# A change to a kernel

A Trainium2 kernel in Tile for eight cores. Each change is traced through the code before it is run; then its result is given, and at the end why.

## The inputs

From the reference program:

~~~python
D_MODEL = 2048
BATCH = 1
SEQ = 256
DEPTH = 2
CTX_LEN = 256
GRID_W = 64
EPS = 1e-6
SHORT_CONV = 3
A_DK = 128
A_DV = 128
A_HEADS = D_MODEL // 128
A_QK = A_HEADS * A_DK
A_WIDTH = A_HEADS * A_DV
DN_CHUNK = 64
B_WIDTH = D_MODEL
C_WIDTH = D_MODEL
C_GROUPS = D_MODEL // 128
C_CHUNK = 128
D_WIDTH = D_MODEL
D_GROUPS = 4
D_GW = D_WIDTH // D_GROUPS
POOL_RADII = (1, 2, 4, 8)
N_EVEN = (DEPTH + 1) // 2
N_ODD = DEPTH // 2
QKV_W = 2 * A_QK + A_WIDTH
EVEN_SPLITS = (QKV_W, QKV_W + A_WIDTH, QKV_W + A_WIDTH + 4 * A_HEADS,
               QKV_W + A_WIDTH + 4 * A_HEADS + B_WIDTH,
               QKV_W + A_WIDTH + 4 * A_HEADS + 2 * B_WIDTH,
               QKV_W + A_WIDTH + 4 * A_HEADS + 3 * B_WIDTH)
EVEN_COLS = QKV_W + A_WIDTH + 4 * A_HEADS + 4 * B_WIDTH
ODD_SPLITS = (2 * C_WIDTH, 3 * C_WIDTH, 3 * C_WIDTH + D_WIDTH)
ODD_COLS = 3 * C_WIDTH + 2 * D_WIDTH
kernel_name = 'hybrid_deltanet_shortconv_chunkmlp_pool_prefix_dit'
~~~

The reference program's inputs, by name, type and shape, before any split over the cores:

~~~text
x: bfloat16 [1, 256, 2048]
c: bfloat16 [1, 2048]
ctx: bfloat16 [1, 256, 2048]
c_ctx: bfloat16 [2048]
ada_w: bfloat16 [2, 2048, 6144]
ada_b: bfloat16 [2, 6144]
norm_w: bfloat16 [2, 2048]
e_w_in: bfloat16 [1, 2048, 16448]
e_conv_qkv: bfloat16 [1, 3, 6144]
e_a_log: bfloat16 [1, 2, 16]
e_dt_bias: bfloat16 [1, 2, 16]
e_head_norm: bfloat16 [1, 128]
e_conv_b: bfloat16 [1, 3, 2048]
e_w_out: bfloat16 [1, 4096, 2048]
o_w_in: bfloat16 [1, 2048, 10240]
o_ln_w: bfloat16 [1, 2048]
o_ln_b: bfloat16 [1, 2048]
o_w_s: bfloat16 [1, 16, 128, 128]
o_b_s: bfloat16 [1, 16, 128]
o_pool_w: bfloat16 [1, 4, 512, 512]
o_pool_scale: bfloat16 [1, 2048]
o_w_out: bfloat16 [1, 4096, 2048]
final_norm_w: bfloat16 [2048]
~~~

## The kernel

This version passes the check below. Parts that the changes do not touch are left out, as marked.

~~~python
import numpy as np
import ml_dtypes
import concourse.bass as bass
from concourse import mybir
BF = mybir.dt.bfloat16
F32 = mybir.dt.float32
ALU = mybir.AluOpType
ACT = mybir.ActivationFunctionType
AX = mybir.AxisListType
EPS = 1e-6
G8 = [list(range(8))]
RADII = (1, 2, 4, 8)
# ... lines 13 to 28 left out
def make_consts():
# ... lines 30 to 32 left out
    same = half[:, None] == half[None, :]
# ... lines 34 to 44 left out
    for par in (0, 1):
        fwd = (half == par)[:, None]
        ok = np.where(fwd, i >= j, i <= j)
        m.append(np.where(ok, 0.0, -1e30))
    c["mneg"] = np.concatenate([m[0], m[0], m[1], m[1]], axis=1)
    for b in (1, 2, 4, 8, 16, 32):
        off = (j // (2 * b) == i // (2 * b)) & (j // b != i // b)
        c["lv%d" % b] = -2.0 * off
    c["ones"] = np.ones((128, 128))
    return c
def kernel(tc, ins, outs):
    nc = tc.nc
    V, A, P, T = nc.vector, nc.scalar, nc.gpsimd, nc.tensor
    import contextlib
    es = contextlib.ExitStack()
    with es:
        sb = es.enter_context(tc.tile_pool(name="sb", bufs=1))
        pp = es.enter_context(tc.tile_pool(name="pp", bufs=1, space=bass.MemoryType.PSUM))
        gd = contextlib.ExitStack()
        pre = contextlib.ExitStack()
        cur = [sb]
        def tl(shape, dt, name, tag=None, bufs=1, pool=None):
# ... lines 67 to 73 stand in the diff
            return cur[0].tile(shape, dt, name=tag, tag=tag, bufs=bufs)
        mh = tl([128, 1], F32, "mh")
        V.memset(mh[:], -0.5)
        def rpow(ap):
            P.tensor_tensor(ap, ap, mh[0:ap.shape[0], :].to_broadcast(list(ap.shape)), ALU.pow)
        ebias = tl([128, 3], F32, "ebias")
        for i_, e_ in enumerate((4 * EPS, 512 * EPS, EPS)):
            V.memset(ebias[:, i_:i_ + 1], e_)
        def rsq(out, src, scale, bi):
            A.activation(out, src, ACT.Ln, scale=scale, bias=ebias[:, bi:bi + 1])
            A.activation(out, out, ACT.Exp, scale=-0.5)
# ... lines 85 to 88 left out
        def after(a, b, sync=True):
            cls = mybir.DependencyClass.Sync if sync else mybir.DependencyClass.NoSync
            tc.add_manual_dep(a.ins, b.ins.name, mybir.DependencyInfo(cls, mybir.DependencyReason.DATA), reason="load order")
        def bulk(out, in_):
# ... lines 93 to 97 left out
            bulkq.append(i_)
# ... lines 99 to 103 left out
        ada0 = [w8("ada0_%d" % t) for t in range(2)]
        cm = make_consts()
        names = list(cm)
        off, n = {}, 0
        for k_ in names:
            off[k_] = (n, cm[k_].shape[1])
            n += cm[k_].shape[1]
        nf = off["id64"][0] + 64
# ... lines 112 to 114 left out
        dma2(out=vr0[0:16, :], in_=ins["c"][0].rearrange("(t p) -> t p", p=128))
        dma2(out=vr0[16:32, :], in_=ins["c_ctx"].rearrange("(t p) -> t p", p=128))
        dma(out=cb[:, 0:nf], in_=cd[:, 0:nf])
        for l in (0, 1):
            dma2(out=vr0[32 + 6 * l:38 + 6 * l, :], in_=ins["ada_b"][l].rearrange("(t q) -> t q", t=3)[:, bass.ds(own_a, 256)].rearrange("t (h p) -> t h p", p=128))
        dma2(out=vr0[44:48, :], in_=ins["norm_w"].rearrange("l (h p) -> (l h) p", p=128))
        for t in (0, 1):
            for hf in (0, 1):
                dma(out=ada0[t][:, hf * 8:hf * 8 + 8, :], in_=ada_v[0][:, hf * 8:hf * 8 + 8, bass.ds(own + 2048 * t, 256)])
        xo_ = tl([64, 2048], BF, "xown", "XT", 2)
        xsp = [tl([128, 2, 2048], BF, "xs%d" % i, "G8", 2) for i in range(2)]
        xs = [xsp[i // 2][:, i % 2, :] for i in range(4)]
        for i in range(4):
            src = ins["x"][0] if i < 2 else ins["ctx"][0]
            dma(out=xs[i], in_=src[(i % 2) * 128:(i % 2) * 128 + 128, :])
        dma(out=xo_[0:32, :], in_=ins["x"][0][bass.ds(pid * 32, 32), :])
        dma(out=xo_[32:64, :], in_=ins["ctx"][0][bass.ds(pid * 32, 32), :])
        cf = tl([128, nf], F32, "cf")
        P.tensor_copy(cf[:], cb[:, 0:nf])
        def C(name):
            o, ww = off[name]
            return cb[:, o:o + ww]
        def CF(name):
            o, ww = off[name]
            return cf[:, o:o + ww]
# ... lines 140 to 164 left out
        W = {}
        def load_w(name, src, coff, ncol=256, pieces=2):
            t_ = w8("w_" + name) if ncol == 256 else tl([128, 16, ncol], BF, "w_" + name)
# ... lines 168 to 179 left out
        def transpose_rows(src, name, pool=None):
            pt = ps("m", dt=BF)
# ... lines 182 to 186 left out
        cur[0] = pre.enter_context(tc.tile_pool(name="pre", bufs=1))
# ... lines 188 to 213 left out
        with tc.collective(replica_groups=G8, shared_outs=[mods[:]], sems=1) as cc:
            inc = cc.remote_dma_broadcast_einops(mods[:], pay0[:].rearrange("p a b -> p (a b)"), remote_sem=cc.sems[0], repeat="R p f -> S p R f")
# ... lines 216 to 221 left out
        for hf in (0, 1):
# ... lines 223 to 225 left out
        for nm in ("v", "q", "cg", "hb", "bg", "zb", "za"):
# ... lines 227 to 247 left out
        for k in range(16):
            pt = ps("m", dt=BF) if k % 3 else ps("acc", 2, BF)
            for i in range(4):
                T.transpose(pt[:, i * 128:i * 128 + 128], xs[i][:, k * 128:k * 128 + 128], C("ident"))
            for s_ in (0, 1):
                o_ = hT[k][:, s_ * 256:s_ * 256 + 256]
                if s_ == 0 or k % 8 == 3:
                    V.tensor_scalar(o_, pt[:, s_ * 256:s_ * 256 + 256], md[:, k, s_:s_ + 1], md[:, k, 2 + s_:3 + s_], ALU.mult, ALU.add)
                else:
                    A.activation(o_, pt[:, s_ * 256:s_ * 256 + 256], ACT.Identity, scale=md[:, k, s_:s_ + 1], bias=md[:, k, 2 + s_:3 + s_])
        h32 = tl([128, 16, 64], F32, "h32")
        for q in (0, 1):
            pt = ps("m")
            for kk in range(8):
                T.transpose(pt[:, kk * 64:kk * 64 + 64], x32[:, (q * 8 + kk) * 128:(q * 8 + kk) * 128 + 128], CF("ident")[0:64, 0:64])
            hv = h32[:, q * 8:q * 8 + 8, :].rearrange("p k (s t) -> p k s t", s=2)
            V.tensor_tensor(hv, pt[:].rearrange("p (k s t) -> p k s t", k=8, s=2), md[:, q * 8:q * 8 + 8, 0:2].unsqueeze(3).to_broadcast([128, 8, 2, 32]), ALU.mult)
            P.tensor_tensor(hv, hv, md[:, q * 8:q * 8 + 8, 2:4].unsqueeze(3).to_broadcast([128, 8, 2, 32]), ALU.add)
        wab32 = tl([128, 16, 64], F32, "wab32")
        P.tensor_copy(wab32[:], wab[:])
        v1 = transpose_rows(vr1, "v1", sb)
        pab = ps("m")
        for k in range(16):
            T.matmul(pab[0:64, 0:64], lhsT=wab32[:, k, :], rhs=h32[:, k, :], start=(k == 0), stop=(k == 15))
        pay_ab = tl([128, 64], F32, "pay_ab", pool=sb)
        V.memset(pay_ab[:], 0.0)
        V.tensor_scalar(pay_ab[0:64, :], pab[0:64, 0:64], v1[0:64, 27:28], None, ALU.add)
        def gather(src, shape, dt, name, tag=None, bufs=1):
            g = sb.tile([128, 8] + shape, dt, name=name, tag=tag or name, bufs=bufs)
            nd = "abc"[:len(shape)]
            pat = "R p %s -> S p R %s" % (" ".join(nd), " ".join(nd))
            with tc.collective(replica_groups=G8, shared_outs=[g[:]], sems=1) as cc:
                inc_ = cc.remote_dma_broadcast_einops(g[:], src, remote_sem=cc.sems[0], repeat=pat)
                cc.wait_inc(cc.sems[0], inc_, acquire=[g[:]])
            return g
        AB = gather(pay_ab[:], [64], F32, "AB")
        dbg("hT", hTa[:])
        pre.close()
        cur[0] = gd.enter_context(tc.tile_pool(name="gd", bufs=1, reuse_waits="tile"))
        def inproj(wt, cols, ntok, tag="acc", bufs=2):
            p_ = ps(tag, bufs)
            m_ = cols.stop - cols.start
            for k in range(16):
                T.matmul(p_[0:m_, 0:ntok], lhsT=wt[:, k, cols], rhs=hT[k][:, 0:ntok], start=(k == 0), stop=(k == 15))
            return p_
        def conv3(src, ntok, taps, tag, eng=V):
            acc = w([128, ntok], F32, tag)
            A.activation(acc[:], src[:, 0:ntok], ACT.Copy, scale=taps[1])
            segs = [(0, 4, 64)] + ([(256, 1, 256)] if ntok == 512 else [])
            for o_, r_, l_ in segs:
                sv = src[:, o_:o_ + r_ * l_].rearrange("p (r l) -> p r l", r=r_)
                av = acc[:, o_:o_ + r_ * l_].rearrange("p (r l) -> p r l", r=r_)
                eng.scalar_tensor_tensor(av[:, :, 1:], sv[:, :, :-1], taps[0], av[:, :, 1:], ALU.mult, ALU.add)
                eng.scalar_tensor_tensor(av[:, :, :-1], sv[:, :, 1:], taps[2], av[:, :, :-1], ALU.mult, ALU.add)
            return acc
        def silu2(out, src, ntok, tag):
# ... lines 304 to 331 stand in the diff
        ab = ab[:].rearrange("p s r t -> p (s r t)")
        py = ps("m")
        pyv = py[:, 0:32].rearrange("p (n c) -> p n c", n=8)
        for n_ in range(8):
            for d in (0, 1):
                t0, _, hf = chunk(n_, d)
                T.matmul(pyv[hf * 64:hf * 64 + 64, n_, :], lhsT=ab[:, t0:t0 + 64], rhs=selt[:, d * 4:d * 4 + 4], start=True, stop=True)
# ... lines 339 to 341 left out
        V.tensor_copy(alog[:], v1[0:64, 28:29].to_broadcast([64, 64]))
# ... lines 343 to 347 left out
        A.activation(coef[:].rearrange("p a b -> p (a b)"), pc[:, 0:8], ACT.Exp)
# ... lines 349 to 353 left out
        A.activation(ee[:], ny[:], ACT.Exp)
        uu = tl([128, 32], F32, "uu")
        V.tensor_scalar(uu[:], ee[:], 1.0, None, ALU.add)
        ll = tl([128, 32], F32, "ll")
        A.activation(ll[:], uu[:], ACT.Ln)
# ... lines 359 to 381 left out
        for par in (0, 1):
            T.matmul(pgt[0:8, par * 128:par * 128 + 128], lhsT=gbc[:, par].rearrange("p a b -> p (a b)"), rhs=CF("ident"), start=True, stop=True)
# ... lines 384 to 388 left out
        V.tensor_tensor_scan(Xf, kp[:], Xf, 0.0, ALU.mult, ALU.add)
# ... lines 390 to 392 left out
        V.tensor_tensor_scan(bo[:], kp4[:], bo[:], 0.0, ALU.mult, ALU.add)
        V.tensor_tensor(X[:, :, 16:].rearrange("p a (b c) -> p a b c", c=16), X[:, :, 16:].rearrange("p a (b c) -> p a b c", c=16),
                        bo[:].rearrange("p (a b) -> p a b", a=4)[:, :, 0:3].unsqueeze(3).to_broadcast([8, 4, 3, 16]), ALU.add)
# ... lines 396 to 399 left out
        V.tensor_tensor(Xo[:, 1], tot.to_broadcast([8, 4, 64]), Xo[:, 0], ALU.subtract)
        pg = ps("m")
        pgv = pg[:, 0:64].rearrange("p (q n h) -> p q n h", q=4, n=8)
        for par in (0, 1):
            for qi in (0, 1):
                T.matmul(pgv[:, qi, par::2, :], lhsT=Xo[:, qi, 2 * par:2 * par + 2, :].rearrange("p a b -> p (a b)"), rhs=CF("ident")[0:8, 0:8], start=True, stop=True)
                T.matmul(pgv[:, 2 + qi, par::2, :], lhsT=X[:, 2 * par + qi, 63:64].to_broadcast([8, 128]), rhs=CF("ident")[0:8, 0:8], start=True, stop=True)
# ... lines 407 to 418 stand in the diff
        A.activation(egh[:], gg[:, 2:4], ACT.Exp)
        egl = tl([128, 8, 2, 2], F32, "egl")
# ... lines 421 to 612 stand in the diff
            cols = slice(h * 128, h * 128 + 128)
            pc_ = inproj(W["cg"], cols, 256)
            cs = w([128, 256], F32, "cs", 1)
            A.copy(cs[:], pc_[:, 0:256])
            ph = inproj(W["hb"], cols, 256)
            ch = w([128, 256], F32, "ch", 1)
            V.tensor_tensor(ch[:], ph[:, 0:256], cs[:], ALU.mult)
            taps = [v1[:, 18 + 2 * jt + h:19 + 2 * jt + h] for jt in range(3)]
            acc = conv3(ch, 256, taps, "cacc256")
            pb = inproj(W["bg"], cols, 256)
            V.tensor_tensor(acc[:], acc[:], pb[:, 0:256], ALU.mult)
            pz = inproj(W["zb"], cols, 256)
            z2 = w([128, 256], F32, "z2")
            silu2(z2[:], pz[:, 0:256], 256, "cth256")
            V.scalar_tensor_tensor(yb[:, h, :], acc[:], 0.5, z2[:], ALU.mult, ALU.mult)
        for h in (0, 1):
            pz = inproj(W["za"], slice(h * 128, h * 128 + 128), 256)
            z2 = tl([128, 256], F32, "za2%d" % h)
            silu2(z2[:], pz[:, 0:256], 256, "cth256")
            V.tensor_scalar(z2[:], z2[:], 0.5, v1[:, 24:25], ALU.mult, ALU.mult)
            za2.append(z2)
        dbg("yb", yb[:])
        YB = gather(yb[:].rearrange("p a b -> p (a b)"), [512], BF, "YB", "G8", 2)
        sqo = w([128, 512], BF, "sq512")
        A.activation(sqo[:], po[:], ACT.Square)
        pq = ps("m")
        T.matmul(pq[:], lhsT=C("ones"), rhs=sqo[:], start=True, stop=True)
        rr = w([128, 512], F32, "rr512", 1)
        rsq(rr[:], pq[:], 1.0 / 128, 2)
        V.tensor_tensor(rr[:], rr[:], po[:], ALU.mult)
        yo = tl([128, 512], BF, "yo")
        for h in (0, 1):
            V.tensor_tensor(yo[:, h * 256:h * 256 + 256], rr[:, h * 256:h * 256 + 256], za2[h][:], ALU.mult)
        dbg("yo", yo[:])
        YO = gather(yo[:], [512], BF, "YO", "G8", 2)
        gd.close()
        cur[0] = es.enter_context(tc.tile_pool(name="l1", bufs=1, reuse_waits="tile"))
        def load_wo(src, name):
            v_ = src.rearrange("(k p) c -> p k c", p=128)
            t_ = [None, None]
            for hf in (1, 0):
                t_[hf] = sb.tile([128, 16, 256], BF, name="%s%d" % (name, hf), tag="XT", bufs=2) if name == "wo0" else w8("%s%d" % (name, hf))
                for q in (0, 1):
                    bulk(out=t_[hf][:, q * 8:q * 8 + 8, :], in_=v_[:, hf * 16 + q * 8:hf * 16 + q * 8 + 8, :])
            return t_
        ada02 = w8("ada0_2")
        bulk(out=ada02[:], in_=ada_v[0][:, :, bass.ds(own + 4096, 256)])
        ada1 = []
        for t in range(3):
            ada1.append(w8("ada1_%d" % t))
            bulk(out=ada1[t][:], in_=ada_v[1][:, :, bass.ds(own + 2048 * t, 256)])
        wo0 = load_wo(ins["e_w_out"][0], "wo0")
# ... lines 665 to 668 left out
        dma(out=rct[:], in_=rcd[bass.ds(pid, 1), :].to_broadcast([128, 256]))
# ... lines 670 to 707 left out
        pt = ps("m", dt=BF)
        for t in (0, 1):
            for e in (0, 1):
                T.transpose(pt[:, e * 256 + t * 128:e * 256 + t * 128 + 128], xo[:, t, e * 128:e * 128 + 128], C("ident"))
        V.tensor_copy(xT[:].rearrange("p a b -> p (a b)"), pt[:, 0:512])
        pay1 = tl([128, 520], BF, "pay1")
        V.memset(pay1[:], 0.0)
        x2 = tl([128, 2, 256], F32, "x2")
        sq2 = tl([128, 2, 256], BF, "sq2")
        for e in (0, 1):
            p_ = ps("acc", 2)
            order = [(YB, 16 + k, k) for k in range(16)] + [(YO, k, k) for k in range(16)]
            for i, (Y, wk_, k) in enumerate(order):
                T.matmul(p_[:, 0:256], lhsT=wo0[wk_ // 16][:, wk_ % 16, e * 128:e * 128 + 128], rhs=Y[:, k // 2, (k % 2) * 256:(k % 2) * 256 + 256], start=(i == 0), stop=(i == 31))
            V.scalar_tensor_tensor(x2[:, e, :], p_[:, 0:256], gt0[e][:], xT[:, e, :], ALU.mult, ALU.add)
            V.tensor_scalar(pay1[:, e * 258:e * 258 + 256], x2[:, e, :], a1[e][:], None, ALU.mult)
            V.tensor_copy(pay1[:, e * 258 + 256:e * 258 + 257], sh1[e][:])
            A.activation(sq2[:, e, :], x2[:, e, :], ACT.Square)
        dbg("x2", x2[:])
        pss = ps("m")
        for t in (0, 1):
            for e in (0, 1):
                T.matmul(pss[:, t:t + 1], lhsT=sq2[:, e, t * 128:t * 128 + 128], rhs=C("ones")[:, 0:1], start=(e == 0), stop=(e == 1))
        def split(dst, src):
            V.tensor_copy(dst[:, :, 0], src)
            V.tensor_tensor(dst[:, :, 1], src, dst[:, :, 0], ALU.subtract)
        split(pay1[:, 516:520].rearrange("p (t q) -> p t q", t=2), pss[:, 0:2])
        HB = gather(pay1[:], [520], BF, "HB", "GH", 1)
        r1 = tl([128, 2], F32, "r1")
        V.tensor_reduce(r1[:], HB[:, :, 516:520].rearrange("p r (t q) -> p t r q", t=2), AX.XY, ALU.add)
        V.tensor_scalar(r1[:], r1[:], 1.0 / 2048, EPS, ALU.mult, ALU.add)
        rpow(r1[:])
        dr = tl([128, 2, 128], F32, "dr")
        for t in (0, 1):
            V.tensor_scalar(dr[:, t, :], CF("ident"), r1[:, t:t + 1], None, ALU.mult)
        prr = ps("m")
# ... lines 744 to 746 left out
        def hb(k, sl):
            return HB[:, k // 2, (k % 2) * 258 + sl.start:(k % 2) * 258 + sl.stop]
        bias = tl([128, 768], F32, "bias")
        shr = [None] * 16
        for (wt, c0, n_, o_) in ((W["vo"], 0, 256, 0), (W["po0"], 0, 256, 256), (W["po1"], 0, 256, 512)):
            pb = ps("acc", 2)
            for k in range(16):
                T.matmul(pb[:, 0:n_], lhsT=hb(k, slice(256, 257)).to_broadcast([128, 128]), rhs=wt[:, k, c0:c0 + n_], start=(k == 0), stop=(k == 15))
            V.tensor_copy(bias[:, o_:o_ + n_], pb[:, 0:n_])
# ... lines 756 to 758 left out
        for t in (0, 1):
            pv_ = ps("acc", 2)
            for k in range(16):
                T.matmul(pv_[:, 0:256], lhsT=hb(k, slice(t * 128, t * 128 + 128)), rhs=W["vo"][:, k, :], start=(k == 0), stop=(k == 15))
            tmp = w([128, 256], F32, "vtmp")
            V.scalar_tensor_tensor(tmp[:], pv_[:, 0:256], r1[:, t:t + 1], bias[:, 0:256], ALU.mult, ALU.add)
# ... lines 765 to 769 left out
            pp_ = ps("acc", 2)
# ... lines 771 to 774 left out
        def tform(wt, h, name):
            p_ = ps("acc", 2)
# ... lines 777 to 839 left out
        for e in (0, 1):
            for t in (0, 1):
                T.transpose(px[:, t * 256 + e * 128:t * 256 + e * 128 + 128], x2[:, e, t * 128:t * 128 + 128], CF("ident"))
        V.tensor_copy(x2t[:].rearrange("p a b -> p (a b)"), px[:])
        dg1 = tl([128, 2, 128], F32, "dg1")
        for e in (0, 1):
            V.tensor_scalar(dg1[:, e, :], CF("ident"), gt1[e][:], None, ALU.mult)
# ... lines 847 to 850 left out
        pay2 = tl([128, 520], BF, "pay2")
        fs = tl([128, 2], F32, "fs")
        for t in (0, 1):
            p_ = ps("acc", 2)
            order = [(YD, 16 + k, k) for k in range(16)] + [(YC, k, k) for k in range(16)]
            for i, (Y, wk_, k) in enumerate(order):
                T.matmul(p_[:, 0:256], lhsT=Y[:, k // 2, (k % 2) * 256 + t * 128:(k % 2) * 256 + t * 128 + 128], rhs=wo1[wk_ // 16][:, wk_ % 16, :], start=(i == 0), stop=(i == 31))
            x3 = w([128, 256], F32, "x3")
            V.tensor_tensor(x3[:], p_[:, 0:256], gtr[:], ALU.mult)
            V.tensor_tensor(x3[:], x3[:], x2t[:, t, :], ALU.add)
            jk = w([128, 256], F32, "vjk")
            A.activation(jk[:], x3[:], ACT.Square, accum_out=fs[:, t:t + 1])
            V.tensor_tensor(pay2[:, t * 256:t * 256 + 256], x3[:], fnw[:], ALU.mult)
        V.memset(pay2[:, 516:520], 0.0)
        split(pay2[:, 512:516].rearrange("p (t q) -> p t q", t=2), fs[:])
        dbg("pay2", pay2[:])
        FB = gather(pay2[:], [520], BF, "FB", "GH", 1)
        r2 = tl([128, 2], F32, "r2")
        V.tensor_reduce(r2[:], FB[:, :, 512:516].rearrange("p r (t q) -> p t r q", t=2), AX.XY, ALU.add)
        V.tensor_scalar(r2[:], r2[:], 1.0 / 2048, EPS, ALU.mult, ALU.add)
        rpow(r2[:])
        for t in (0, 1):
            ot = w([128, 2048], BF, "ot", 2)
            V.tensor_scalar(ot[:].rearrange("p (r c) -> p r c", r=8), FB[:, :, t * 256:t * 256 + 256], r2[:, t:t + 1], None, ALU.mult)
            dma(out=outs[0][0][t * 128:t * 128 + 128, :], in_=ot[:])
~~~

## The check

Each version is built for the chip and then run in the instruction-level simulator with its race detector on. The run must end, and the outputs must be finite and agree with the reference within bounds. A version can fail by a data race, a semaphore race, a deadlock, NaN or inf, wrong values, a read of memory that it has not written, or a refusal by the build. The simulator fills memory that was never written with NaN and refuses most reads of bytes that still belong to an earlier tile. Tile gives a tile its slot at its first write; tiles of one tag take their slots in the order in which the code first writes them, while other ready work may be reordered; a deadlock over slots is found when the kernel is built.

## Change 1, to the kernel above

~~~diff
--- before.py
+++ after.py
@@ -67,7 +67,7 @@
             return (pool or cur[0]).tile(shape, dt, name=name, tag=tag or name, bufs=bufs)
         def w8(name, ncol=256):
             return sb.tile([128, 16, ncol], BF, name=name, tag="W8", bufs=7)
-        def ps(tag="m", bufs=4, dt=F32):
+        def ps(tag="m", bufs=5, dt=F32):
             n = 512 if dt == F32 else 1024
             return pp.tile([128, n], dt, name="ps_" + tag, tag="ps_" + tag, bufs=bufs)
         def w(shape, dt, tag, bufs=2):
@@ -304,28 +304,34 @@
             t_ = w([128, ntok], F32, tag, 1)
             A.activation(t_[:], src, ACT.Tanh, scale=0.5)
             V.scalar_tensor_tensor(out, t_[:], 1.0, src, ALU.add, ALU.mult)
-        kT, vT, qT = [], [], []
-        for nm, idx, ntok, lst in (("k", 1, 512, kT), ("v", 2, 512, vT), ("q", 0, 256, qT)):
+        def project(nm, idx, h, ntok):
+            p_ = inproj(W[nm], slice(h * 128, h * 128 + 128), ntok)
+            taps = [v1[:, jt * 6 + idx * 2 + h:jt * 6 + idx * 2 + h + 1] for jt in range(3)]
+            acc = conv3(p_, ntok, taps, "cacc%d" % ntok)
+            s2 = tl([128, ntok], BF, "s2%s%d" % (nm, h))
+            silu2(s2[:], acc[:], ntok, "cth%d" % ntok)
+            return s2
+        def inv_norm(srcs, ntok, scale, name):
+            nt = ntok // 128
+            pq = ps("m")
             for h in (0, 1):
-                p_ = inproj(W[nm], slice(h * 128, h * 128 + 128), ntok)
-                taps = [v1[:, jt * 6 + idx * 2 + h:jt * 6 + idx * 2 + h + 1] for jt in range(3)]
-                acc = conv3(p_, ntok, taps, "cacc%d" % ntok)
-                s2 = tl([128, ntok], BF, "s2%s%d" % (nm, h))
-                silu2(s2[:], acc[:], ntok, "cth%d" % ntok)
-                if nm != "v":
-                    sq = w([128, ntok], BF, "sq%d" % ntok)
-                    P.tensor_tensor(sq[:], s2[:], s2[:], ALU.mult)
-                    pq = ps("m")
-                    T.matmul(pq[:, 0:ntok], lhsT=C("ones"), rhs=sq[:], start=True, stop=True)
-                    rr = w([128, ntok], F32, "rr%d" % ntok, 1)
-                    rsq(rr[:], pq[:, 0:ntok], *((1.0, 0) if nm == "k" else (128.0, 1)))
-                    V.tensor_tensor(s2[:], s2[:], rr[:], ALU.mult)
-                lst.append(s2)
+                sq = w([128, ntok], BF, "sq%d" % ntok)
+                A.activation(sq[:], srcs[h][:], ACT.Square)
+                for t in range(nt):
+                    T.matmul(pq[:, t * 2 + h:t * 2 + h + 1], lhsT=sq[:, t * 128:t * 128 + 128], rhs=C("ones")[:, 0:1], start=True, stop=True)
+            rn = tl([128, nt, 2], F32, name)
+            rf = rn[:].rearrange("p a b -> p (a b)")
+            V.tensor_scalar(rf, pq[:, 0:nt * 2], scale, 4 * EPS * scale, ALU.mult, ALU.add)
+            rpow(rf)
+            return rn
         BASE = (256, 0)
         def chunk(n, d):
             s, m = n // 4, n % 4
             c_ = m if d == 0 else 3 - m
             return BASE[s] + 64 * c_, c_, c_ % 2
+        HS = (slice(0, 64), slice(64, 128))
+        MSEL = (slice(0, 4, 3), slice(1, 3))
+        kT = [project("k", 1, h, 512) for h in (0, 1)]
         ab = tl([64, 2, 8, 32], F32, "ab", "dg", 1)
         for s in (0, 1):
             A.copy(ab[:, s], AB[0:64, :, s * 32:s * 32 + 32])
@@ -407,12 +413,21 @@
         gg = tl([128, 4, 8, 2], F32, "gg")
         V.tensor_copy(gg[:].rearrange("p q n h -> p (q n h)"), pg[:, 0:64])
         dbg("gg", gg[:])
+        rkn = inv_norm(kT, 512, 1.0, "rkn")
+        rkp = tl([128, 8, 2], F32, "rkp")
+        for hf in (0, 1):
+            for q in (0, 1):
+                tlx = q if hf == 0 else 1 - q
+                V.tensor_copy(rkp[HS[hf]].rearrange("p (s m) h -> p s m h", s=2)[:, :, MSEL[q], :],
+                              rkn[HS[hf]].rearrange("p (s t) h -> p s t h", s=2)[:, ::-1, tlx, :].unsqueeze(2).to_broadcast([64, 2, 2, 2]))
         sc_ = tl([128, 4, 8, 2], F32, "sc_")
         V.tensor_tensor(sc_[:, 3], gg[:, 0], gb[:, :, 2:4], ALU.add)
         A.activation(sc_[:, 0], sc_[:, 3], ACT.Exp)
         A.activation(sc_[:, 1], gg[:, 1], ACT.Exp)
         A.activation(sc_[:, 2], gb[:, :, 2:4], ACT.Exp)
         V.tensor_scalar(sc_[:, 2], sc_[:, 2], 0.5, None, ALU.mult)
+        V.tensor_tensor(sc_[:, 3], sc_[:, 2], rkp[:], ALU.mult)
+        V.tensor_tensor(sc_[:, 0:2], sc_[:, 0:2], rkp[:].unsqueeze(1).to_broadcast([128, 2, 8, 2]), ALU.mult)
         egc = tl([128, 4, 2], F32, "egc")
         A.activation(egc[:], gg[:, 0, 4:8], ACT.Exp)
         egh = tl([128, 2, 8, 2], F32, "egh")
@@ -421,192 +436,224 @@
         for d in (0, 1):
             V.tensor_copy(egl[:, 0::2, d, :], egh[:, d, 0::2, :])
             V.tensor_copy(egl[:, 1::2, d, :], egh[:, 1 - d, 1::2, :])
-        nat = tl([128, 2, 3, 4, 2], F32, "nat")
-        for d in (0, 1):
-            for m in range(4):
-                _, c_, hf = chunk(m, d)
-                hs = slice(hf * 64, hf * 64 + 64)
-                for s in (0, 1):
-                    V.tensor_copy(nat[hs, d, :, (1 - s) * 2 + c_ // 2, :], sc_[hs, 0:3, s * 4 + m, :])
-        def expmat(rows, cols, s, name):
-            dg = w([128, 8, 64], F32, "dg", 1)
-            V.tensor_tensor(dg[:], CF("id64").unsqueeze(1).to_broadcast([128, 8, 64]),
-                            rows.rearrange("p n h -> p (n h)").unsqueeze(2).to_broadcast([128, 8, 64]), ALU.mult)
+        def cols8(ap):
+            return ap.rearrange("p n h -> p (n h)").unsqueeze(2).to_broadcast([128, 8, 64])
+        def diag(ap, dt, name, tag, eng=V):
+            o = tl([128, 8, 64], dt, name, tag, 2)
+            eng.tensor_tensor(o[:], CF("id64").unsqueeze(1).to_broadcast([128, 8, 64]), cols8(ap), ALU.mult)
+            return o
+        def v8(ap):
+            return ap[:].rearrange("p (a b) -> p a b", a=8)
+        Es, Ns = [], []
+        for s in (0, 1):
+            n0 = s * 4
+            gcs = gg[:, 0, n0:n0 + 4, :]
+            dg = diag(gcs, F32, "dg%d" % s, "dg")
+            dgb = diag(sc_[:, 3, n0:n0 + 4, :], BF, "dgb%d" % s, "dgb", P)
             pe = ps("m")
             T.matmul(pe[:].rearrange("p (a b) -> p a b", a=2), lhsT=C("ident"), rhs=C("mneg").unsqueeze(1).to_broadcast([128, 2, 256]), start=True, stop=False)
             T.matmul(pe[:], lhsT=CF("bones"), rhs=dg[:].rearrange("p a b -> p (a b)"), start=False, stop=True)
             df = w([128, 8, 64], F32, "df", 1)
-            V.tensor_tensor(df[:], pe[:].rearrange("p (a b) -> p a b", a=8),
-                            cols.rearrange("p n h -> p (n h)").unsqueeze(2).to_broadcast([128, 8, 64]), ALU.subtract)
-            e_ = tl([128, 8, 64], BF, name, "E")
+            V.tensor_tensor(df[:], v8(pe), cols8(gcs), ALU.subtract)
+            e_ = tl([128, 8, 64], BF, "E%d" % s)
             A.activation(e_[:], df[:], ACT.Exp)
-            return e_
-        kg, kbg, vb = [], [], []
-        kts = tl([128, 8, 128], BF, "kts", "kw", 2)
-        vts = tl([128, 8, 128], BF, "vts", "kw", 2)
-        for src, dst in ((kT, kts), (vT, vts)):
-            pt = ps("u", 1, BF)
-            for t in range(4):
-                for h in (0, 1):
-                    T.transpose(pt[:, t * 256 + h * 128:t * 256 + h * 128 + 128], src[h][:, t * 128:t * 128 + 128], C("ident"))
-            A.copy(dst[:].rearrange("p a b -> p (a b)"), pt[:])
-        for d in (0, 1):
-            for kind, src, lst, nm in ((0, kts, kbg, "kbg"), (1, kts, kg, "kg"), (2, vts, vb, "vb")):
-                o = tl([128, 4, 2, 128], BF, "%s%d" % (nm, d))
-                (P if kind == 1 else V).tensor_tensor(o[:].rearrange("p t h c -> p (t h) c"), src[:],
-                                nat[:, d, kind].rearrange("p t h -> p (t h)").unsqueeze(2).to_broadcast([128, 8, 128]), ALU.mult)
-                lst.append(o)
-        Rf = []
-        wTn = []
-        for s in (0, 1):
-            n0 = s * 4
-            E = expmat(gg[:, 0, n0:n0 + 4, :], gg[:, 0, n0:n0 + 4, :], s, "E%d" % s)
-            dgb = tl([128, 8, 64], BF, "dgb", "dge")
-            V.tensor_tensor(dgb[:], CF("id64").unsqueeze(1).to_broadcast([128, 8, 64]),
-                            sc_[:, 2, n0:n0 + 4, :].rearrange("p n h -> p (n h)").unsqueeze(2).to_broadcast([128, 8, 64]), ALU.mult)
-            pB = ps("m")
-            T.matmul(pB[:], lhsT=C("bones"), rhs=dgb[:].rearrange("p a b -> p (a b)"), start=True, stop=True)
-            EB = tl([128, 8, 64], BF, "EB")
-            V.tensor_tensor(EB[:], pB[:].rearrange("p (a b) -> p a b", a=8), E[:], ALU.mult)
+            P.tensor_tensor(e_[:], e_[:], cols8(rkp[:, n0:n0 + 4, :]), ALU.mult)
+            Es.append(e_)
             pG = ps("m")
             pGv = pG[:].rearrange("p (m h i) -> p m h i", m=4, h=2)
             for m in range(4):
                 for h in (0, 1):
                     for d in (0, 1):
                         t0, _, hf = chunk(n0 + m, d)
-                        T.matmul(pGv[hf * 64:hf * 64 + 64, m, h, :], lhsT=kT[h][:, t0:t0 + 64], rhs=kT[h][:, t0:t0 + 64], start=True, stop=True)
-            N = tl([128, 8, 64], BF, "N%d" % s, "N")
-            V.tensor_tensor(N[:], pG[:].rearrange("p (a b) -> p a b", a=8), EB[:], ALU.mult)
-            NL = {}
-            for b in (1, 2, 4, 8, 16, 32):
-                NL[b] = tl([128, 8, 64], BF, "NL%d_%d" % (b, s), "NL%d" % b)
-                P.tensor_tensor(NL[b][:], N[:], C("lv%d" % b).unsqueeze(1).to_broadcast([128, 8, 64]), ALU.mult)
-            idb = C("id64").unsqueeze(1).to_broadcast([128, 8, 64])
-            RT = w([128, 8, 2, 64], BF, "RT", 3)
-            V.tensor_tensor(RT[:, :, 0, :], NL[1][:], idb, ALU.add)
-            pU = ps("u", 1)
+                        T.matmul(pGv[HS[hf], m, h, :], lhsT=kT[h][:, t0:t0 + 64], rhs=kT[h][:, t0:t0 + 64], start=True, stop=True)
+            N = tl([128, 8, 64], BF, "N%d" % s)
+            V.tensor_tensor(N[:], v8(pG), e_[:], ALU.mult)
+            pB = ps("m")
+            T.matmul(pB[:], lhsT=C("bones"), rhs=dgb[:].rearrange("p a b -> p (a b)"), start=True, stop=True)
+            V.tensor_tensor(N[:], v8(pB), N[:], ALU.mult)
+            Ns.append(N)
+        vT = [project("v", 2, h, 512) for h in (0, 1)]
+        kts = tl([128, 8, 128], BF, "kts")
+        vts = tl([128, 8, 128], BF, "vts")
+        for src, dst in ((kT, kts), (vT, vts)):
+            pt = ps("m", dt=BF)
+            for t in range(4):
+                for h in (0, 1):
+                    T.transpose(pt[:, t * 256 + h * 128:t * 256 + h * 128 + 128], src[h][:, t * 128:t * 128 + 128], C("ident"))
+            A.copy(dst[:].rearrange("p a b -> p (a b)"), pt[:])
+        NL = [{}, {}]
+        RT = [None, None]
+        idb = C("id64").unsqueeze(1).to_broadcast([128, 8, 64])
+        LV = (1, 2, 4, 8, 16, 32)
+        for b in LV:
+            for s in (0, 1):
+                NL[s][b] = tl([128, 8, 64], BF, "NL%d_%d" % (b, s))
+                (V if b == 1 else P).tensor_tensor(NL[s][b][:], Ns[s][:], C("lv%d" % b).unsqueeze(1).to_broadcast([128, 8, 64]), ALU.mult)
+        for s in (0, 1):
+            rt = w([128, 8, 2, 64], BF, "RT%d" % s)
+            V.tensor_tensor(rt[:, :, 0, :], NL[s][1][:], idb, ALU.add)
+            pU = ps("m")
             for pr in range(8):
-                for hf in (0, 1):
-                    hs = slice(hf * 64, hf * 64 + 64)
-                    T.matmul(pU[hs, pr * 64:pr * 64 + 64], lhsT=NL[1][hs, pr, :], rhs=C("id64")[hs, :], start=True, stop=True)
-            V.tensor_tensor(RT[:, :, 1, :], pU[:].rearrange("p (a b) -> p a b", a=8), idb, ALU.add)
-            for b in (2, 4, 8, 16, 32):
-                last = b == 32
-                pU = ps("u", 1)
+                for hs in HS:
+                    T.matmul(pU[hs, pr * 64:pr * 64 + 64], lhsT=NL[s][1][hs, pr, :], rhs=C("id64")[hs, :], start=True, stop=True)
+            V.tensor_tensor(rt[:, :, 1, :], v8(pU), idb, ALU.add)
+            RT[s] = rt
+        Ru, Rw = [None, None], [None, None]
+        for b in LV[1:]:
+            for s in (0, 1):
+                n0 = s * 4
+                rt = RT[s]
+                pU = ps("m")
                 for pr in range(8):
-                    for hf in (0, 1):
-                        hs = slice(hf * 64, hf * 64 + 64)
-                        T.matmul(pU[hs, pr * 64:pr * 64 + 64], lhsT=NL[b][hs, pr, :], rhs=RT[hs, pr, 1, :], start=True, stop=True)
-                U = w([128, 8, 64], BF, "U")
+                    for hs in HS:
+                        T.matmul(pU[hs, pr * 64:pr * 64 + 64], lhsT=NL[s][b][hs, pr, :], rhs=rt[hs, pr, 1, :], start=True, stop=True)
+                U = w([128, 8, 64], BF, "U%d" % s, 1)
                 A.copy(U[:].rearrange("p a b -> p (a b)"), pU[:])
-                RTn = w([128, 8, 2, 64], BF, "RT", 3)
-                if last:
+                if b == 32:
                     pR = ps("m")
-                    T.matmul(pR[:].rearrange("p (a b) -> p a b", a=8), lhsT=C("ident"), rhs=RT[:, :, 0, :], start=True, stop=True)
+                    T.matmul(v8(pR), lhsT=C("ident"), rhs=rt[:, :, 0, :], start=True, stop=True)
                     for pr in range(8):
-                        for hf in (0, 1):
-                            hs = slice(hf * 64, hf * 64 + 64)
-                            T.matmul(pR[hs, pr * 64:pr * 64 + 64], lhsT=U[hs, pr, :], rhs=RT[hs, pr, 0, :], start=False, stop=True, skip_group_check=True)
-                    Rl = tl([128, 8, 64], BF, "R_%d" % s)
-                    V.tensor_copy(Rl[:].rearrange("p a b -> p (a b)"), pR[:])
-                    Rf.append(Rl)
-                else:
-                    for q in (0, 1):
-                        pR = ps("m")
-                        T.matmul(pR[:], lhsT=C("ident"), rhs=RT[:, q * 4:q * 4 + 4].rearrange("p a b c -> p (a b c)"), start=True, stop=True)
-                        for pi in range(4):
-                            pr = q * 4 + pi
-                            for hf in (0, 1):
-                                hs = slice(hf * 64, hf * 64 + 64)
-                                T.matmul(pR[hs, pi * 128:pi * 128 + 64], lhsT=U[hs, pr, :], rhs=RT[hs, pr, 0, :], start=False, stop=True, skip_group_check=True)
-                                T.matmul(pR[hs, pi * 128 + 64:pi * 128 + 128], lhsT=RT[hs, pr, 0, :], rhs=U[hs, pr, :], start=False, stop=True, skip_group_check=True)
-                        (A.copy if q else V.tensor_copy)(RTn[:, q * 4:q * 4 + 4].rearrange("p a b c -> p (a b c)"), pR[:])
-                    RT = RTn
-            wt_ = tl([128, 2, 4, 2, 64], BF, "wTn%d" % s, "kw", 2)
-            for hf in (0, 1):
-                pw = ps("m")
-                hs = slice(hf * 64, hf * 64 + 64)
-                for m in range(4):
-                    d = 0 if m % 2 == hf else 1
-                    t0, c_, _ = chunk(n0 + m, d)
-                    ti = (1 - s) * 2 + c_ // 2
-                    for h in (0, 1):
-                        T.matmul(pw[:, (m * 2 + h) * 64:(m * 2 + h) * 64 + 64], lhsT=kbg[d][hs, ti, h, :], rhs=Rf[s][hs, m * 2 + h, :], start=True, stop=True)
-                V.tensor_scalar(wt_[:, hf].rearrange("p b c e -> p (b c e)"), pw[:], -1.0, None, ALU.mult)
-            wTn.append(wt_)
+                        for hs in HS:
+                            T.matmul(pR[hs, pr * 64:pr * 64 + 64], lhsT=U[hs, pr, :], rhs=rt[hs, pr, 0, :], start=False, stop=True, skip_group_check=True)
+                    Ru[s] = tl([128, 8, 64], BF, "Ru%d" % s)
+                    Rw[s] = tl([128, 8, 64], BF, "Rw%d" % s)
+                    V.tensor_tensor(Ru[s][:], v8(pR), cols8(sc_[:, 2, n0:n0 + 4, :]), ALU.mult)
+                    V.tensor_tensor(Rw[s][:], v8(pR), cols8(sc_[:, 0, n0:n0 + 4, :]), ALU.mult)
+                    continue
+                rn = w([128, 8, 2, 64], BF, "RT%d" % s)
+                for q in (0, 1):
+                    pR = ps("m")
+                    if q:
+                        T.matmul(pR[:], lhsT=C("ident"), rhs=rt[:, q * 4:q * 4 + 4].rearrange("p a b c -> p (a b c)"), start=True, stop=True)
+                    kw = dict(start=False, stop=True, skip_group_check=True) if q else dict(start=True, stop=True)
+                    for pi in range(4):
+                        pr = q * 4 + pi
+                        for hs in HS:
+                            T.matmul(pR[hs, pi * 128:pi * 128 + 64], lhsT=U[hs, pr, :], rhs=rt[hs, pr, 0, :], **kw)
+                            T.matmul(pR[hs, pi * 128 + 64:pi * 128 + 128], lhsT=rt[hs, pr, 0, :], rhs=U[hs, pr, :], **kw)
+                    dst = rn[:, q * 4:q * 4 + 4].rearrange("p a b c -> p (a b c)")
+                    if q:
+                        A.copy(dst, pR[:])
+                    else:
+                        V.tensor_tensor(dst, pR[:], rt[:, 0:4].rearrange("p a b c -> p (a b c)"), ALU.add)
+                RT[s] = rn
+        qT = [project("q", 0, h, 256) for h in (0, 1)]
+        rqn = inv_norm(qT, 256, 128.0, "rqn")
+        rqp = tl([128, 4, 2], F32, "rqp")
+        for hf in (0, 1):
+            for q in (0, 1):
+                tlx = q if hf == 0 else 1 - q
+                V.tensor_copy(rqp[HS[hf], MSEL[q], :], rqn[HS[hf], tlx, :].unsqueeze(1).to_broadcast([64, 2, 2]))
         pQ = ps("m")
         pQv = pQ[:].rearrange("p (m h i) -> p m h i", m=4, h=2)
         for m in range(4):
             for h in (0, 1):
                 for d in (0, 1):
                     t0, _, hf = chunk(4 + m, d)
-                    T.matmul(pQv[hf * 64:hf * 64 + 64, m, h, :], lhsT=kT[h][:, t0:t0 + 64], rhs=qT[h][:, t0:t0 + 64], start=True, stop=True)
-        AT = tl([128, 4, 2, 2, 64], BF, "AT", "dg")
+                    T.matmul(pQv[HS[hf], m, h, :], lhsT=kT[h][:, t0:t0 + 64], rhs=qT[h][:, t0:t0 + 64], start=True, stop=True)
+        dgq = diag(rqp[:], BF, "dgq", "dgb")
+        V.tensor_tensor(Es[1][:], v8(pQ), Es[1][:], ALU.mult)
+        pB = ps("m")
+        T.matmul(pB[:], lhsT=C("bones"), rhs=dgq[:].rearrange("p a b -> p (a b)"), start=True, stop=True)
+        AT = tl([128, 4, 2, 2, 64], BF, "AT")
         P.memset(AT[:], 0.0)
-        E0v = E[:].rearrange("p (m h) i -> p m h i", m=4)
+        Ev = Es[1][:].rearrange("p (m h) i -> p m h i", m=4)
+        pBv = pB[:].rearrange("p (m h i) -> p m h i", m=4, h=2)
         for hf in (0, 1):
-            hs = slice(hf * 64, hf * 64 + 64)
-            for ms, blk in ((slice(0, 4, 3), hf), (slice(1, 3), 1 - hf)):
-                V.tensor_tensor(AT[hs, ms, :, blk, :], pQv[hs, ms, :, :], E0v[hs, ms, :, :], ALU.mult)
-        dge = tl([128, 8, 64], BF, "dge")
-        V.tensor_tensor(dge[:], CF("id64").unsqueeze(1).to_broadcast([128, 8, 64]),
-                        egc[:].rearrange("p n h -> p (n h)").unsqueeze(2).to_broadcast([128, 8, 64]), ALU.mult)
+            for q in (0, 1):
+                V.tensor_tensor(AT[HS[hf], MSEL[q], :, (hf + q) % 2, :], pBv[HS[hf], MSEL[q], :, :], Ev[HS[hf], MSEL[q], :, :], ALU.mult)
+        V.tensor_tensor(egc[:], egc[:], rqp[:], ALU.mult)
+        dge = diag(egc[:], BF, "dge", "dgb")
         qg = []
         for hf, cn in ((0, "hlo"), (1, "hhi")):
             pr_ = ps("m")
             T.matmul(pr_[:], lhsT=C(cn), rhs=dge[:].rearrange("p a b -> p (a b)"), start=True, stop=True)
             o = tl([128, 4, 2, 64], BF, "qg%d" % hf)
             pv = pr_[:].rearrange("p (m h i) -> p m h i", m=4, h=2)
+            for q in (0, 1):
+                c_ = (0, 2)[q] if hf == 0 else (3, 1)[q]
+                for h in (0, 1):
+                    V.tensor_tensor(o[:, MSEL[q], h, :], pv[:, MSEL[q], h, :], qT[h][:, c_ * 64:c_ * 64 + 64].unsqueeze(1).to_broadcast([128, 2, 64]), ALU.mult)
+            qg.append(o)
+        PT, Qm = [], []
+        for n_ in range(7):
+            s, m = n_ // 4, n_ % 4
+            pu = ps("m")
+            puv = pu[:].rearrange("p (h a c) -> p h a c", h=2, a=2)
+            for d in (0, 1):
+                t0, c_, hf = chunk(n_, d)
+                ti = (1 - s) * 2 + c_ // 2
+                for h in (0, 1):
+                    T.matmul(puv[HS[hf], h, 0, :], lhsT=Ru[s][HS[hf], m * 2 + h, :], rhs=vts[HS[hf], ti * 2 + h, :], start=True, stop=True)
+                    if n_:
+                        T.matmul(puv[HS[hf], h, 1, :], lhsT=Rw[s][HS[hf], m * 2 + h, :], rhs=kts[HS[hf], ti * 2 + h, :], start=True, stop=True)
+            na = 2 if n_ else 1
+            uw = w([128, 2, 2, 128], BF, "uw", 2)
+            V.tensor_tensor(uw[:, :, 0:na, :], puv[:, :, 0:na, :], sc_[:, 1, n_, :].unsqueeze(2).unsqueeze(3).to_broadcast([128, 2, na, 128]), ALU.mult)
+            qn, pn = [None, None], [None, None]
+            for d in (0, 1):
+                t0, c_, hf = chunk(n_, d)
+                ti = (1 - s) * 2 + c_ // 2
+                pq = ps("m")
+                pqv = pq[:].rearrange("p (h a c) -> p h a c", h=2, a=2)
+                for h in (0, 1):
+                    T.matmul(pqv[:, h, 0, :], lhsT=kts[HS[hf], ti * 2 + h, :], rhs=uw[HS[hf], h, 0, :], start=True, stop=True)
+                    if n_:
+                        T.matmul(pqv[:, h, 1, :], lhsT=uw[HS[hf], h, 1, :], rhs=kts[HS[hf], ti * 2 + h, :], start=True, stop=True)
+                qn[d] = tl([128, 2, 128], BF, "Q%d_%d" % (n_, d))
+                A.copy(qn[d][:], pqv[:, :, 0, :])
+                if n_:
+                    pn[d] = tl([128, 2, 128], BF, "P%d_%d" % (n_, d))
+                    for h in (0, 1):
+                        V.scalar_tensor_tensor(pn[d][:, h, :], C("ident"), egl[:, n_, d, h:h + 1], pqv[:, h, 1, :], ALU.mult, ALU.subtract)
+            PT.append(pn)
+            Qm.append(qn)
+        S = [list(Qm[0])]
+        for n_ in range(1, 7):
+            sn = []
+            for d in (0, 1):
+                p_ = ps("m")
+                for h in (0, 1):
+                    T.matmul(p_[:, h * 128:h * 128 + 128], lhsT=PT[n_][d][:, h, :], rhs=S[-1][d][:, h, :], start=True, stop=True)
+                o = tl([128, 2, 128], BF, "S%d_%d" % (n_, d), "S%d" % d, 5)
+                V.tensor_tensor(o[:].rearrange("p h c -> p (h c)"), p_[:, 0:256], Qm[n_][d][:].rearrange("p h c -> p (h c)"), ALU.add)
+                sn.append(o)
+            S.append(sn)
+        wTn = []
+        for hf in (0, 1):
+            pw = ps("m")
             for m in range(4):
                 d = 0 if m % 2 == hf else 1
-                t0, _, _ = chunk(4 + m, d)
+                t0, c_, _ = chunk(4 + m, d)
                 for h in (0, 1):
-                    V.tensor_tensor(o[:, m, h, :], pv[:, m, h, :], qT[h][:, t0:t0 + 64], ALU.mult)
-            qg.append(o)
+                    T.matmul(pw[:, (m * 2 + h) * 64:(m * 2 + h) * 64 + 64], lhsT=kts[HS[hf], (c_ // 2) * 2 + h, :], rhs=Rw[1][HS[hf], m * 2 + h, :], start=True, stop=True)
+            o = tl([128, 4, 2, 64], BF, "wTn%d" % hf)
+            A.mul(o[:].rearrange("p b c e -> p (b c e)"), pw[:], -1.0)
+            wTn.append(o)
         zer = tl([128, 1], BF, "zer")
         V.memset(zer[:], 0.0)
-        S = None
         po = ps("o", 1)
         T.matmul(po[:], lhsT=C("ident"), rhs=zer[:].to_broadcast([128, 512]), start=True, stop=True)
-        for n_ in range(8):
-            s, m = n_ // 4, n_ % 4
+        pov = po[:].rearrange("p (h c i) -> p h c i", h=2, c=4)
+        kw = dict(start=False, stop=True, skip_group_check=True)
+        for m in range(4):
+            n_ = 4 + m
+            Sx = S[n_ - 1]
             p1 = ps("m")
             T.matmul(p1[:, 0:256], lhsT=C("ident"), rhs=zer[:].to_broadcast([128, 256]), start=True, stop=True)
             for d in (0, 1):
                 t0, c_, hf = chunk(n_, d)
-                hs = slice(hf * 64, hf * 64 + 64)
-                ti = (1 - s) * 2 + c_ // 2
+                ti = c_ // 2
                 for h in (0, 1):
-                    T.matmul(p1[hs, h * 128:h * 128 + 128], lhsT=Rf[s][hs, m * 2 + h, :], rhs=vb[d][hs, ti, h, :], start=False, stop=True, skip_group_check=True)
-                    if S is not None:
-                        T.matmul(p1[hs, h * 128:h * 128 + 128], lhsT=wTn[s][:, hf, m, h, :], rhs=S[:, d, h, :], start=False, stop=True, skip_group_check=True)
+                    T.matmul(p1[HS[hf], h * 128:h * 128 + 128], lhsT=Ru[1][HS[hf], m * 2 + h, :], rhs=vts[HS[hf], ti * 2 + h, :], **kw)
+                    T.matmul(p1[HS[hf], h * 128:h * 128 + 128], lhsT=wTn[hf][:, m, h, :], rhs=Sx[d][:, h, :], **kw)
             vn = w([128, 2, 128], BF, "vn", 3)
             V.tensor_copy(vn[:].rearrange("p h c -> p (h c)"), p1[:, 0:256])
-            if s == 1:
-                pov = po[:].rearrange("p (h c i) -> p h c i", h=2, c=4)
-                for h in (0, 1):
-                    for d in (0, 1):
-                        t0, c_, hf = chunk(n_, d)
-                        T.matmul(pov[:, h, c_, :], lhsT=S[:, d, h, :], rhs=qg[hf][:, m, h, :], start=False, stop=True, skip_group_check=True)
-                    T.matmul(pov[:, h, (slice(0, 4, 3) if m in (0, 3) else slice(1, 3)), :], lhsT=vn[:, h, :], rhs=AT[:, m, h], start=False, stop=True, skip_group_check=True)
-            if n_ < 7:
-                Sn = w([128, 2, 2, 128], BF, "S", 3)
-                if S is not None:
-                    Sd = w([128, 4, 128], F32, "Sd")
-                    P.tensor_tensor(Sd[:], S[:].rearrange("p a b c -> p (a b) c"),
-                                    egl[:, n_].rearrange("p a b -> p (a b)").unsqueeze(2).to_broadcast([128, 4, 128]), ALU.mult)
+            for h in (0, 1):
                 for d in (0, 1):
                     t0, c_, hf = chunk(n_, d)
-                    hs = slice(hf * 64, hf * 64 + 64)
-                    ti = (1 - s) * 2 + c_ // 2
-                    p2 = ps("m")
-                    for h in (0, 1):
-                        T.matmul(p2[:, h * 128:h * 128 + 128], lhsT=kg[d][hs, ti, h, :], rhs=vn[hs, h, :], start=True, stop=True)
-                    if S is None:
-                        V.tensor_copy(Sn[:, d].rearrange("p b c -> p (b c)"), p2[:, 0:256])
-                    else:
-                        V.tensor_tensor(Sn[:, d].rearrange("p b c -> p (b c)"), Sd[:, d * 2:d * 2 + 2].rearrange("p a b -> p (a b)"), p2[:, 0:256], ALU.add)
-                S = Sn
+                    T.matmul(pov[:, h, c_, :], lhsT=Sx[d][:, h, :], rhs=qg[hf][:, m, h, :], **kw)
+                T.matmul(pov[:, h, (MSEL[0] if m in (0, 3) else MSEL[1]), :], lhsT=vn[:, h, :], rhs=AT[:, m, h], **kw)
         yb = tl([128, 2, 256], BF, "yb")
         za2 = []
         for h in (0, 1):
~~~

### Trace

1. Hunks in diff order.
 - `ps`: default `bufs` 4 to 5.
 - `project` and `inv_norm` replace the projection loop. Norms become per-token columns `rkn`, `rqn`; `HS` and `MSEL` are added.
 - `rkp` is built and folded into `sc_[:, 0:2]` and `sc_[:, 3]`.
 - `nat`, `expmat`, `kbg`, `kg`, `vb` are dropped. `diag` uses tags `dg` and `dgb`, two slots each.
 - The inverse is interleaved over `s`, with tags `RT0`/`RT1`, `U0`/`U1` and twelve `NL` tags.
 - The scan becomes `P`/`Q` tiles, `S0`/`S1` with five slots, and `uw`, `Ru`, `Rw`, `wTn`.

2. PSUM banks. Before: `m` 4, `acc` 2, `u` 1, `o` 1, which is 8. After: 5 + 2 + 1 = 8, since every printed `ps("u", 1)` is removed. In the new text `pQ` is read before `pB` is first written, and `pu` before `pq`, so neither pair has to be live together. Five slots cover that.

3. `rkp` mapping. `chunk(0, 0)` gives c=0, hf=0; `chunk(0, 1)` gives c=3, hf=1; m=1 gives c=1 (hf 1) and c=2 (hf 0); m=3 gives c=3 (hf 1) and c=0 (hf 0). So half 0 needs token tile 0 for m in {0,3} and tile 1 for {1,2}; half 1 needs the opposite. `tlx = q if hf == 0 else 1 - q` gives exactly that. `BASE = (256, 0)` puts s=0 in tiles 2 and 3, which `[:, ::-1, tlx, :]` reverses to. Two halves times two `MSEL` sets cover every partition and every m, so no byte of `rkp` is unwritten. `rqp` has the same map for s=1. The printed lines hold no other negative step on a slice, and the builder's handling of it is not shown.

4. Scaling. Is any norm lost or doubled? `N` is raw G times `e_` (row scaled by `rkp`) times `pB` (column scaled by `sc_[:, 3]` = `sc_[:, 2]` times `rkp`): one factor per side. The attention block reads `Es[1]` with the row factor and `dgq` for the query. `egc` takes `rqp` before `dge`. The constants `scale, 4 * EPS * scale` give 4 EPS for k and 512 EPS for q, matching `ebias`. No factor is lost.

5. Recurrence. `pqv[:, h, 1, :]` is W-transposed times K, with `lhsT=uw[HS[hf], h, 1, :]`. `pn` is ident times `egl` minus that, and as `lhsT` it gives (egl I − KᵀW)S. Adding `Qm` gives the old update. For n_=0 only a=0 is written, and `na = 1` limits the read. For n_=6 both columns are written and read. `qg` chooses chunks 0, 2 for half 0 and 3, 1 for half 1, which agrees with step 3.

6. PSUM flags. In `pqv`, `pG` and `inv_norm` each region receives one `start=True` matmul. The Trainium skill's PSUM page says such a start clears bits and not data, so finished neighbours keep their values. For q=0 in the inverse, `rt` is added on the Vector engine, with `**kw` starting each region. For q=1 a full-bank start precedes the `start=False` writes. Both are sound.

7. Slots. `S%d` gets six tiles, n_=1..6, in five slots. Tile 6 takes tile 1's slot; tile 1 is last read at n_=2, and the output loop reads only `S[3]` to `S[6]`. `RT%d` holds old and new in two slots. `U%d` at one slot is consumed before the next level. No cycle appears.

8. Operands. Every Pool instruction added works on SBUF (`diag` with `P`, `e_` times `rkp`, `rpow`). Each Vector instruction has at most one PSUM tensor. The matmul operands on `HS[hf]` start at partition 0 or 64 together.

9. Tag `dg`. `ab = tl([64, 2, 8, 32], F32, "ab", "dg", 1)` remains while `diag` asks 2 for the same tag in the same pool. Elsewhere in the printed code a tag keeps one count. Whether the builder takes the maximum or refuses is not shown; either slot count would run in order.

10. Space, because sharing was dropped. Change in `gd`, in bytes per partition: dg +2048, dgb against the old dge +1024, E +1024, EB −1024, N +1024, NL +6144, RT +2048, Ru/Rw +2048, wTn +2048, AT (formerly in `dg`) +2048, kbg/kg/vb −12288, S +2048, Sd −4096, Q and P +13312, uw +2048, rr256 and nat −1216. That is about +18240, which is not small.

11. Printed total for `sb`: W8 7 × 8192 = 57344; XT 16384; G8 16384; `hT`, 16 × 512 bf16, 16384, live through `inproj` (GH may share it); `cb` at least 1244 columns, 2488; `cf` at least 1280; AB 2048; `pay_ab` 256. Sum 112568.

12. Printed total for `gd`:
 - Projection: cacc512 4096, cth512 2048, s2 5120, sq512 2048, sq256 1024, cacc256 2048, cth256 1024. Running 17408.
 - Matrices: df 2048, dg 4096, dgb 2048, E 2048, N 2048, NL 12288, RT 8192, U 2048, Ru/Rw 4096. Running 56320.
 - State: kts/vts 4096, wTn 2048, AT 2048, qg 2048, S 5120, Q/P 13312, uw 2048, vn 1536. Running 88576.
 - Tail: cs 1024, ch 1024, z2 2048, za2 2048, rr512 2048, yb 1024, yo 1024. Sum 98816.

13. Together 211384. The SBUF page gives 224 KiB active less 16 KiB scratch, about 208 KiB, leaving about 1,400. Still to place: `gg` 256, `sc_` 256, `egh` 128, `egl` 128, `uu` 128, `ll` 128, `rkn` and `rkp` 128, small ones about 100 (about 1250), then `v1`, `alog`, `ee`, and `X`, `Xo`, `kp`, where `Xo` is [8, 2, 4, 64], 2048 if fp32. With `X` and `kp` at 1024 each this reaches about 217000, past the limit. Their allocation lines are left out and they may share tags, as `ab` does.

14. Weighing. Indexing, scaling, flags and slot order all close. The remaining fault is at build time: per-partition space goes past 208 KiB by about 4 KB unless unseen tags share, with the mixed `dg` count and the reversed slice as lesser build risks. The forecast is a refusal by the build for lack of space. The uncertainty is real, because several allocations and the exact reserve are not printed.

Verdict before the run: the build refuses it (chance of passing: 42 in 100).

### Result

The version was refused by the build.

~~~text
AssertionError: In a pool, same tags must have the same bufs, align_bytes and offset, but bufs 2 != 1 or align_bytes 32 != 32 or offset None != None for dg
~~~

## Trying a fix

Step 9 found this: for tag `dg`, `diag` asks the message's 2 slots, `ab` its 1; the 32s and Nones agree. A repair needs one count. One slot in `diag` costs no space and suits `ab`; `dgb` keeps two. No other printed tag in one pool mixes counts.

~~~diff
--- before.py
+++ after.py
@@ -440,5 +440,5 @@
             return ap.rearrange("p n h -> p (n h)").unsqueeze(2).to_broadcast([128, 8, 64])
         def diag(ap, dt, name, tag, eng=V):
-            o = tl([128, 8, 64], dt, name, tag, 2)
+            o = tl([128, 8, 64], dt, name, tag, 1 if tag == "dg" else 2)
             eng.tensor_tensor(o[:], CF("id64").unsqueeze(1).to_broadcast([128, 8, 64]), cols8(ap), ALU.mult)
             return o
~~~

Every printed `dg` tile now asks one slot. `ab`, `dg0` and `dg1` are written in that order, and each one's readers need nothing from the next, so one slot makes no cycle. It also takes 2048 bytes off the trace's total of about 217000, which still exceeds about 208 KiB unless left-out tiles share tags. The reversed slice in `rkp` and that space total are the faults the refusal may have hidden. Chance of passing: 62 in 100.

The patched version was refused by the build.

~~~text
ValueError: Not enough space for pool "gd" with 100.8125 kb per partition, max_allocated=0 in MemoryType.SB. There was 86.21875 kb per partition left
Pool allocated at kernel.py:286
~~~

### A second try, on top of the first

The `dg` refusal is gone; a fault it hid shows. Pool `gd` asks 100.8125 kb per partition, 86.21875 are left: 14.59375 short, 14944 bytes. The change gave tiles with separate lifetimes separate tags. The largest group is the twelve `NL` tags, 12288 bytes, though each level reads one tile per `s`. `AT` left `dg`, adding 2048. A repair must free 14944 bytes and keep the interleaved inverse. Making `NL` at its level, two slots per `s`, frees 8192. `AT` back in `dg`, `wTn` on dead `N0`/`N1`, `qg` on dead `E0`/`E1` and `rr` on idle `cth512` free 2048 each. The sum is 16384. The `P`/`Q` tiles stay separate, as the scan reads them after all are made.

~~~diff
--- before.py
+++ after.py
@@ -486,8 +486,9 @@
         idb = C("id64").unsqueeze(1).to_broadcast([128, 8, 64])
         LV = (1, 2, 4, 8, 16, 32)
-        for b in LV:
-            for s in (0, 1):
-                NL[s][b] = tl([128, 8, 64], BF, "NL%d_%d" % (b, s))
-                (V if b == 1 else P).tensor_tensor(NL[s][b][:], Ns[s][:], C("lv%d" % b).unsqueeze(1).to_broadcast([128, 8, 64]), ALU.mult)
+        def level(s, b, eng):
+            NL[s][b] = tl([128, 8, 64], BF, "NL%d_%d" % (b, s), "NL%d" % s, 2)
+            eng.tensor_tensor(NL[s][b][:], Ns[s][:], C("lv%d" % b).unsqueeze(1).to_broadcast([128, 8, 64]), ALU.mult)
+        for s in (0, 1):
+            level(s, 1, V)
         for s in (0, 1):
             rt = w([128, 8, 2, 64], BF, "RT%d" % s)
@@ -503,4 +504,5 @@
             for s in (0, 1):
                 n0 = s * 4
+                level(s, b, P)
                 rt = RT[s]
                 pU = ps("m")
@@ -556,5 +558,5 @@
         pB = ps("m")
         T.matmul(pB[:], lhsT=C("bones"), rhs=dgq[:].rearrange("p a b -> p (a b)"), start=True, stop=True)
-        AT = tl([128, 4, 2, 2, 64], BF, "AT")
+        AT = tl([128, 4, 2, 2, 64], BF, "AT", "dg")
         P.memset(AT[:], 0.0)
         Ev = Es[1][:].rearrange("p (m h) i -> p m h i", m=4)
@@ -569,5 +571,5 @@
             pr_ = ps("m")
             T.matmul(pr_[:], lhsT=C(cn), rhs=dge[:].rearrange("p a b -> p (a b)"), start=True, stop=True)
-            o = tl([128, 4, 2, 64], BF, "qg%d" % hf)
+            o = tl([128, 4, 2, 64], BF, "qg%d" % hf, "E%d" % hf)
             pv = pr_[:].rearrange("p (m h i) -> p m h i", m=4, h=2)
             for q in (0, 1):
@@ -628,5 +630,5 @@
                 for h in (0, 1):
                     T.matmul(pw[:, (m * 2 + h) * 64:(m * 2 + h) * 64 + 64], lhsT=kts[HS[hf], (c_ // 2) * 2 + h, :], rhs=Rw[1][HS[hf], m * 2 + h, :], start=True, stop=True)
-            o = tl([128, 4, 2, 64], BF, "wTn%d" % hf)
+            o = tl([128, 4, 2, 64], BF, "wTn%d" % hf, "N%d" % hf)
             A.mul(o[:].rearrange("p b c e -> p (b c e)"), pw[:], -1.0)
             wTn.append(o)
@@ -685,5 +687,5 @@
         pq = ps("m")
         T.matmul(pq[:], lhsT=C("ones"), rhs=sqo[:], start=True, stop=True)
-        rr = w([128, 512], F32, "rr512", 1)
+        rr = w([128, 512], F32, "cth512", 1)
         rsq(rr[:], pq[:], 1.0 / 128, 2)
         V.tensor_tensor(rr[:], rr[:], po[:], ALU.mult)
~~~

The pool falls by 16384 bytes to 84.8125 kb, under the 86.21875 left, with 1440 bytes spare. Each shared slot's earlier tile has its last reader before the new tile's first write: `AT` reads `E1` before `qg1`, and level 32 reads `N1` before `wTn1`. No cycle follows, and sizes within a tag are equal. Remaining risks are a left-out `ps("u", 1)`, which would make nine PSUM banks, and values or races that only a run shows. Chance of passing: 77 in 100.

The patched version passed the check.

The run confirms that `gd` fits and that the reused slots and the reversed slice pass; the patched version was not run on a chip. It cures both faults. `dg` keeps one slot, and at most two `NL` tiles per `s` hold slots at once. No run tested the five space savings apart. The `S%d` tags, five slots each, are another place to save.

## Why change 1 failed

The first rule is the message's own: tiles of one tag in one pool must agree in `bufs`, `align_bytes` and offset; here only `bufs` differed. In the passing kernel `ab`, the old `dg` and `AT`, through the default `bufs=1`, all asked for one slot. The change raised one user and left `ab` as it was. `cur[0]` is `gd` for both, so both counts met in one pool.

The second rule concerns space. A pool reserves, for each tag, its slot count times its largest tile, for as long as the pool is open. While the pool is open, a tag whose tiles are dead still holds its bytes, and without `offset=` only a later tile of the same tag can use them. Before the change, sharing protected these lines: `AT` used `dg`, `wTn%d` used `kw`, and `E`, `N` and each `NL%d` served both values of `s`. Step 10 puts the growth at 18240 bytes. The repair that passed puts tiles with separate lifetimes on common tags; fewer slots or smaller tiles would also free bytes.

On a chip. The build refuses this version, so no program exists and nothing reaches a chip.

The trace in hindsight. The forecast was right: the build refused the version, and the space fault of steps 10 to 14 was real, though the build reported the tag first. Step 9 quoted both counts and left the builder's rule open. Step 14 then ranked them as a lesser build risk, yet they alone are enough for a refusal.

The size in step 14, "about 4 KB", was too low. After the first try, which had already saved 2048 bytes, `gd` was still 14944 short, so the version as changed was 16992 over. Most of the miss lies outside `gd`, in what step 11's printed total leaves out: its 112568 would leave about 100,300 of step 13's roughly 208 KiB, and the message leaves 86.21875 kb, 88288 bytes. Step 13 also gives `rkn` and `rkp` 128 bytes; [128, 4, 2] and [128, 8, 2] in fp32 are 32 and 64 bytes, 96 together.

The reversed slice of step 3, a doubt there, passed the build and the check in the patched version.

To carry over. When a change gives a pool tag a new buffer count, list every printed tile of that tag in that pool, unchanged lines included, and compare their `bufs` values. When it also splits shared tags, add up each tag's slots times its largest tile, since a dead tile's tag keeps its bytes.
